# A change to a kernel

A Trainium2 kernel in raw Bass. Each change is traced through the code before it is run; then its result is given, and at the end why.

## The inputs

From the reference program:

~~~python
D_MODEL = 2048
BATCH = 1
SEQ = 512
DEPTH = 1
DEC_BATCH = 8
DEC_SEQ = 4
PAST_LEN = 4096
PAGE_SIZE = 128
D_MIX = D_MODEL
D_GLA = D_MIX // 2
GLA_HEADS = 4
GLA_DK = D_GLA // 2 // GLA_HEADS
GLA_DV = D_GLA // GLA_HEADS
GLA_RANK = 16
GLA_TAU = 16.0
GLA_CHUNK = 64
D_CONV = D_MIX // 4
CONV_W = 3
D_CM = D_MIX // 4
CM_HEADS = 4
CM_HD = D_CM // CM_HEADS
CM_CHUNK = 128
D_FF = ((8 * D_MODEL + 3 * 256 - 1) // (3 * 256)) * 256
EPS = 1e-6
IN_SIZES = (GLA_HEADS * GLA_DK, GLA_HEADS * GLA_DK, D_GLA, D_GLA, GLA_RANK,
            D_CONV, D_CONV, D_CONV, D_CM, D_CM)
D_IN = sum(IN_SIZES)
kernel_name = "hybrid_gla_shortconv_chunkmlp_step"
_drawn_inputs = setup_inputs
def setup_inputs(seed: int = 0) -> dict:
    key = jax.random.key(seed)
    ks = jax.random.split(key, 24)
    nrm = lambda k, s: jax.random.normal(k, s, dtype=jnp.float32)
    return {
        "x_prompt": nrm(ks[0], (BATCH, SEQ, D_MODEL)),
        "x_sample": nrm(ks[1], (DEC_BATCH, DEC_SEQ, D_MODEL)),
        "state_gla": nrm(ks[2], (DEPTH, DEC_BATCH, GLA_HEADS, GLA_DK, GLA_DV)),
        "state_conv": nrm(ks[3], (DEPTH, DEC_BATCH, CONV_W - 1, D_CONV)),
        "norm1_g": 1.0 + 0.05 * nrm(ks[4], (DEPTH, D_MODEL)),
        "w_in": nrm(ks[5], (DEPTH, D_MODEL, D_IN)) * D_MODEL ** -0.5,
        "w_a2": nrm(ks[6], (DEPTH, GLA_RANK, GLA_HEADS * GLA_DK)) * GLA_RANK ** -0.5,
        "b_a": 0.1 * nrm(ks[7], (DEPTH, GLA_HEADS * GLA_DK)),
        "gla_g": 1.0 + 0.05 * nrm(ks[8], (DEPTH, D_GLA)),
        "conv_w": nrm(ks[9], (DEPTH, CONV_W, D_CONV)) * CONV_W ** -0.5,
        "conv_b": 0.01 * nrm(ks[10], (DEPTH, D_CONV)),
        "cm_ln_g": 1.0 + 0.05 * nrm(ks[11], (DEPTH, D_CM)),
        "cm_ln_b": 0.01 * nrm(ks[12], (DEPTH, D_CM)),
        "cm_ws": 0.1 * nrm(ks[13], (DEPTH, CM_HEADS, CM_CHUNK, CM_CHUNK)),
        "cm_bs": 1.0 + 0.1 * nrm(ks[14], (DEPTH, CM_HEADS, CM_CHUNK)),
        "w_out": nrm(ks[15], (DEPTH, D_MIX, D_MODEL)) * D_MIX ** -0.5,
        "norm2_g": 1.0 + 0.05 * nrm(ks[16], (DEPTH, D_MODEL)),
        "w_gate": nrm(ks[17], (DEPTH, D_MODEL, D_FF)) * D_MODEL ** -0.5,
        "w_up": nrm(ks[18], (DEPTH, D_MODEL, D_FF)) * D_MODEL ** -0.5,
        "w_down": nrm(ks[19], (DEPTH, D_FF, D_MODEL)) * D_FF ** -0.5,
        "final_g": 1.0 + 0.05 * nrm(ks[20], (D_MODEL,)),
    }
def setup_inputs(seed=0):
    import zlib
    import numpy as np
    out = dict(_drawn_inputs(seed))
    spreads = {}
    factors = {'gla_g': 3.239, 'conv_b': 8.0, 'cm_ln_b': 5.759, 'cm_bs': 3.194, 'norm2_g': 2.826}
    for name, (base, spread) in spreads.items():
        noise = np.random.default_rng([zlib.crc32(name.encode()), seed]).standard_normal(out[name].shape)
        drawn = base * np.exp(spread * noise) if base else spread * noise
        out[name] = __import__('jax').numpy.asarray(drawn.astype(out[name].dtype))
    for name, factor in factors.items():
        out[name] = (out[name] * factor).astype(out[name].dtype)
    return out
~~~

## The kernel

This version passes the check below. Parts that the changes do not touch are left out, as marked.

~~~python
from contextlib import ExitStack
import concourse.bass as bass
from concourse import mybir
F32 = mybir.dt.float32
F32R = mybir.dt.float32r
I32 = mybir.dt.int32
ALU = mybir.AluOpType
ACT = mybir.ActivationFunctionType
P = 128
D = 2048
KT = D // P
TP = 512
DB, DS = 8, 4
TS = DB * DS
T = TP + TS
QB = P + DS
TH = T // 2
# ... lines 18 to 23 left out
FT = DFF // P
# ... lines 25 to 45 left out
BATCHES = KT // 4
C_B = C_OUT + NP * BATCHES
C_ST = C_B + KT
NS = FT + NCH * BATCHES
HID_FORM = (0, 3, 6, 1, 4, 2, 5)
TAIL = NS - BATCHES
C11, C22, C12, C21 = range(4)
PARTS = ((0, 1), (1, 1), (0, 0), (1, 0))
HELD = TAIL - 1
# ... lines 55 to 77 left out
def mixer_plan():
# ... lines 79 to 84 left out
    order = [piece for c in sorted(plan) for piece in plan[c]]
# ... lines 86 to 94 left out
def build(nc, xT, w_alr, w_in, w_kv, w_kc, w_oa, w_out, w_gu, w_d4, w_d3, vecs, wa2, wm, wsbd, bs, s0, cbuf, ident, tri, maskA, maskS,
          bmask, yT, gla_p, gla_s, conv_o, cmv):
    with ExitStack() as ctx:
# ... lines 98 to 104 left out
        rstd = sb("rstd", [P, T])
# ... lines 106 to 193 left out
        acc = [ctx.enter_context(nc.psum_tensor(f"acc{i}", [P, 2, 512], F32)) for i in range(2)]
        g01 = ctx.enter_context(nc.psum_tensor("g01", [P, 2, 512], F32))
        g23 = ctx.enter_context(nc.psum_tensor("g23", [P, 2, 512], F32))
        g = [g01[:, 0, :], g01[:, 1, :], g23[:, 0, :], g23[:, 1, :]]
        w_11, w_21 = w_raw[:, 0, :], w_raw[:, 1, :]
        pa, pb, pc, pd = acc[1], acc[0], g01, g23
# ... lines 200 to 208 left out
        sq4 = [b.rearrange("p (q t) -> p q t", q=2) for b in (tmp[:, 0, :], tmp[:, 1, :], gate, up)]
# ... lines 210 to 313 left out
        c_read = sem("c_read")
# ... lines 315 to 326 left out
        part_sq = sem("part_sq")
        part_add = sem("part_add")
        std_row = sem("std_row")
        factor = sem("factor")
        factor_copy = sem("factor_copy")
        out_v = sem("out_v")
        out_p = sem("out_p")
        stored = sem("stored")
        plan, order = mixer_plan()
        def number(piece):
            return order.index(piece) + 1
        def parts(kinds, piece):
            return sum(p[0] in kinds for p in order[:number(piece)])
        def landed(c, slot):
            skipped = 0 if c < C_Q else NPQ * NQ if c < C_OUT else NPQ * NQ + NP * BATCHES
            return (c - skipped) * 8 - 8 * (slot % RAW)
        def done_q(n):
            return C_Q + n + 1
        def split_q(n):
            return C_Q + n - 1
        def rhs_kv(idx, j):
            if idx in (0, 3, 5):
                k, a = 2 * j + (idx > 0), int(idx == 5)
                return op_hi[:, k, a * TH:(a + 1) * TH], op_lo[:, k, a * TH:(a + 1) * TH]
            b = T_OF[(1, 2, 4, 6).index(idx)]
            return th[:, b, j, :], tl[:, b, j, :]
        def block_kv(idx):
            return (w_11[:, 0:HQ * P], kv_s[:], kv_s[:], kv_12[:], w_11[:, 0:HQ * P], kv_s[:], kv_22[:])[idx]
        def slot_kv(n):
            return (C_Q + n) % RING
        def done(n):
            return C_ST + n + 1
        def split(n):
# ... lines 360 to 365 stand in the diff
            return C_OUT + n + 1
        def split_a(n):
            return C_OUT + n - 1
        def block_a(idx):
            return (w_11, w_s[:], w_s[:], w_12[:], w_11, w_s[:], w_22[:])[idx]
        def rows(b):
            return trunk[:, 4 * b:4 * b + 4, :].rearrange("p (q r) (t c) -> p q r t c", r=2, t=2)
        def pairs_of(s):
            return PAIRS_H[(s - FT) // BATCHES]
        def other_22(s):
            return FT + 3 <= s < TAIL and s % 2
        def home_22(s):
            return tmp[:].rearrange("p a t -> p (a t)")[:, 0:CH] if other_22(s) else w_22[:]
        def wait_22(engine, s):
            others = sum(bool(other_22(i)) for i in range(s + 1))
            if other_22(s):
                engine.wait_ge(blk_22_in, 16 * others)
            else:
                engine.wait_ge(blk_in[2], 16 * (s + 1 - others))
        def block_of(s, idx):
            return (w_11, w_s[:], w_s[:], w_12[:], w_11 if s <= FT else w_t, w_s[:], home_22(s))[idx]
        def product_at(s, pos):
            return LAST_ORDER[pos] if s == NS - 1 else HELD_ORDER[pos] if s == HELD else pos
        def held_block(s, pos):
            return s == NS - 1 and pos in (6, 8)
        def columns(s):
            return CH if s < FT else 2 * pairs_of(s) * P
        block = ctx.enter_context(nc.Block())
        @block.sync
        def _(sp):
# ... lines 396 to 508 left out
            def load_block(s, j):
# ... lines 510 to 525 left out
                elif j == 2 and FT + 3 < s <= TAIL:
# ... lines 527 to 584 left out
            for s in range(FT + 1, NS):
                for j in (1, 3, 0, 2) if s == FT + 1 else (2, 0, 1, 3) if FT + 3 <= s <= TAIL else (0, 1, 3, 2):
# ... lines 587 to 605 left out
            for i, j in enumerate((3, 2)):
                sp.dma_start(w_raw[:, i, :], w_d4[4 * (HELD - FT - 2 * BATCHES) + j]).then_inc(held_in[i], 16)
# ... lines 608 to 618 left out
        def _(pool):
# ... lines 620 to 635 left out
            for i, a in enumerate((1, 0)):
                pool.wait_ge(factor, i + 1)
                pool.wait_ge(y_scaled, KT + 4 * i)
                for k in range(NV_OUT, KT, 2):
                    y = trunk[:, k:k + 2, a * TH:(a + 1) * TH]
                    nc.gpsimd.tensor_tensor(y_out[a][k // HP][:, k % HP:k % HP + 2, :], y, rstd[:, a * TH:(a + 1) * TH].unsqueeze(1).to_broadcast([P, 2, TH]),
                                            ALU.mult).then_inc(out_p, 1)
        @block.scalar
        def _(act):
# ... lines 645 to 712 left out
            def post(kind, i):
                act.wait_ge(inter, number((kind, i)))
                last = None
                if kind == "var1":
                    last = nc.scalar.activation(two(rstd[:]), g01[:, :, 0:TH], ACT.Sqrt, bias=EPS, scale=1.0 / D)
# ... lines 718 to 720 left out
                elif kind == "z":
# ... lines 722 to 726 left out
                    for j in js:
                        last = nc.scalar.activation(loga[0:rows, j, :], loga[0:rows, j, :], ACT.Exp, scale=-1.0)
# ... lines 729 to 733 left out
                elif kind == "b":
                    w = 4 * (P if i < 4 else TS)
                    nc.scalar.activation(ex_p[:, 0:w], g[0][:, 0:w], ACT.Exp).then_inc(a_to_v, 1)
                    nc.scalar.activation(ex_n[:, 0:w], g[0][:, 0:w], ACT.Exp, scale=-1.0).then_inc(a_to_v, 1)
# ... lines 738 to 747 left out
                elif kind == "var_cm":
                    last = nc.scalar.activation(two(lnb[:]), g23[:, :, 0:TH], ACT.Sqrt, bias=EPS, scale=1.0 / (4 * P))
# ... lines 750 to 762 left out
                elif kind == "on":
                    last = nc.scalar.activation(two(orstd), g01[:, :, 0:TH], ACT.Sqrt, bias=EPS, scale=1.0 / DV)
                if last is None:
                    last = act.nop()
# ... lines 767 to 795 left out
            def mix_block_hi(s, idx):
# ... lines 797 to 801 left out
                if idx == 4:
                    act.wait_ge(acc_free, N_IN)
                    if s:
                        act.wait_ge(ca_read, 4 * (s - 1) + C22 + 1)
                    nc.scalar.copy(pb[:, :, 0:TH], pa[:, :, 0:TH]).then_inc(seeded_a, 1)
                if idx == 5:
                    if s:
                        act.wait_ge(ca_read, 4 * (s - 1) + C12 + 1)
                    else:
                        act.wait_ge(mix_done, KT)
                    nc.scalar.copy(aside[:, :, 1, :], pc[:, :, 0:TH]).then_inc(p5_aside, 1)
# ... lines 813 to 819 left out
            def bank_read_kv(s, piece):
                if s >= 2:
                    act.wait_ge(kv_read, 4 * (s - 2) + piece + 1)
            def seed_d_kv(s):
                side = slice(s % 2, s % 2 + 1)
                bank_read_kv(s, C21)
                nc.scalar.copy(pd[:, side, 0:TH], pb[:, side, 0:TH]).then_inc(seeded_d_kv, 1)
            def kv_block_hi(s, pos):
# ... lines 828 to 831 left out
                if pos == 4:
                    if s == 0:
                        act.wait_ge(acc_free, 5)
                    bank_read_kv(s, C22)
                    nc.scalar.copy(pb[:, side, 0:TH], pa[:, side, 0:TH]).then_inc(seeded_kv, 1)
                if pos == 5:
                    bank_read_kv(s, C12)
                    if s == 0:
                        act.wait_ge(sq_add, KT)
                    nc.scalar.copy(aside[:, side, 1, :], pc[:, side, 0:TH]).then_inc(p5_kv, 1)
# ... lines 842 to 873 left out
            for c in range(C_T, C_OUT):
                act.wait_ge(chunk_done, c + 1)
                if c >= C_OUT - 4:
# ... lines 877 to 883 left out
                    continue
# ... lines 885 to 888 left out
                        post(kind, i)
                if c == OSQ_AT:
                    act.wait_ge(post_v, parts(V_KINDS, ("p", PAIRS - 1)))
                    act.wait_ge(post_a, parts(A_KINDS, ("p", PAIRS - 1)))
                    out_squares(0)
                split_hi(c + 4, c + 4)
                if c == MIX_SINGLE_AT:
                    mix_single_hi()
                if c + 2 in QS_AT:
                    split_s0_hi(QS_AT.index(c + 2))
            def square(src, n):
                if n >= 2:
                    act.wait_ge(hsq_add, n if n < KT else n + 1)
                nc.scalar.activation(tmp[:, n % 2, :], src, ACT.Square).then_inc(hsq_done, 1)
            def residual_out(m):
                act.wait_ge(acc_free, N_IN + m + 1)
                nc.scalar.mul(trunk[:, m, :], hst[:, m % 4, :], vec[:, V_G2 + m:V_G2 + m + 1]).then_inc(xg_done, 1)
            def single_hi(i):
                act.wait_ge(xg_done, 2 * i + 2)
                nc.scalar.copy(sg_hi[:, 0, i, :], xg[:, i, 0, :])
                nc.scalar.copy(sg_hi[:, 1:3, i, :], xg[:, i, 2:4, :]).then_inc(sg_h, 1)
            def last_single_hi(i):
                act.wait_ge(xg_done, KT - 1 + i)
                b = slice(0, 1) if i == 0 else slice(1, 3)
                t = slice(0, 1) if i == 0 else slice(2, 4)
                nc.scalar.copy(sg_hi[:, b, T_LAST, :], xg[:, T_LAST, t, :]).then_inc(sg_h, 1)
            def form_t_hi(f, at, end, made):
                act.wait_ge(chunk_done, C_B if f < 2 else C_ST)
                act.wait_ge(t_made, made)
                nc.scalar.copy(opf_hi[:, f, at:end], xg[:, at:end, T_OF[f], :]).then_inc(t_hi, 1)
# ... lines 919 to 925 stand in the diff
                bank_read(s, C21)
                nc.scalar.copy(pd[:, sides(s), 0:TH], pb[:, sides(s), 0:TH]).then_inc(seeded_d, 1)
            def bank_copy(s, idx):
                act.wait_ge(chunk_done, done(at(s) + idx - 4))
                if idx == 1 and s >= 2 and s - 1 != HELD:
                    seed_d(s - 1)
                if idx == 0 and s == 1:
                    act.wait_ge(chunk_done, done(4))
                    seed_d(0)
                if idx == 4:
                    bank_read(s, C22)
                    nc.scalar.copy(pb[:, sides(s), 0:TH], pa[:, sides(s), 0:TH]).then_inc(seeded, 1)
                if idx == 5:
                    if s == 0:
                        act.wait_ge(h_out, 16 * HK)
                    if s > FT:
                        act.wait_ge(summed, s - FT)
                    else:
                        bank_read(s, C12)
                    to_sbuf(up_sb[:, :, 1, :], pc, s, p5_out)
                if idx == 6:
                    to_sbuf(up_sb[:, :, 0, :], pb, s, u2_out)
            def block_hi(s, idx, copied=False):
                n = at(s) + idx
                if not copied:
                    bank_copy(s, idx)
                which = product_at(s, idx)
                src = block_of(s, which)
                if held_block(s, idx):
                    i = (6, 8).index(idx)
# ... lines 956 to 988 left out
            def part_square(i):
# ... lines 990 to 992 left out
                nc.scalar.activation(sq4[i], part_of(i), ACT.Square).then_inc(part_sq, 1)
            def part_gain(i):
                act.wait_ge(part_sq, i + 1)
# ... lines 996 to 999 left out
            def last_square(q):
                act.wait_ge(y_part, 4 + q)
                nc.scalar.activation(sq4[3][:, q, :], part_of(3)[:, q, :], ACT.Square).then_inc(part_sq, 1)
            def last_gain(q):
                act.wait_ge(part_sq, 4 + q)
# ... lines 1005 to 1060 left out
            def std():
                act.wait_ge(var_done, 1)
                for a, t in enumerate((pc, pd)):
                    last = nc.scalar.activation(rstd[:, a * TH:(a + 1) * TH], t[:, 1, 0:TH], ACT.Sqrt, bias=EPS,
                                                scale=1.0 / D)
                last.then_inc(std_done, 1)
            for s in range(1, NS - 1):
                for idx in range(NP if s != HELD else len(HELD_ORDER)):
                    if s == HELD and idx >= 3:
# ... lines 1070 to 1073 left out
                        continue
# ... lines 1075 to 1090 left out
                    if s > TAIL and idx >= 3:
                        finish(4 * (s - 1 - TAIL) + idx - 3)
            def row_std(a, sums, n):
                act.wait_ge(var_done, n)
                nc.scalar.activation(rstd[:, a * TH:(a + 1) * TH], sums, ACT.Sqrt, bias=EPS, scale=1.0 / D)\
                    .then_inc(std_row, 1)
            def copy_factor(a, bank, n):
                act.wait_ge(factor, n)
                nc.scalar.copy(bank, rstd[:, a * TH:(a + 1) * TH]).then_inc(factor_copy, 1)
# ... lines 1100 to 1119 left out
            act.wait_ge(c_read, 4 * NS + 4 + 2)
# ... lines 1121 to 1125 left out
            row_std(1, pc[:, 1, 0:TH], 2)
            copy_factor(1, pc[:, 0, 0:TH], 1)
# ... lines 1128 to 1132 left out
            row_std(0, pa[:, 0, 0:TH], 3)
            copy_factor(0, pa[:, 1, 0:TH], 2)
        @block.tensor
        def _(pe):
# ... lines 1137 to 1197 left out
            def piece(kind, i):
# ... lines 1199 to 1216 left out
                if kind == "var1":
                    pe.wait_ge(zeroed, 4)
                    pe.wait_ge(sq_add, KT)
                    last = ones_product(g01, rstd[:])
# ... lines 1221 to 1316 left out
            banks = (pa, pc, pb, pa, pb, pc, pd)
            def tile_half(c):
                t, half = tile_of(c), c % 2
                chunk(c, c, t, t, range(HK * half, HK * (half + 1)), half == 0, half == 1)
                for kind, i in plan.get(c, ()):
                    piece(kind, i)
            def kv_product(s, pos):
# ... lines 1324 to 1327 left out
                if idx is None:
                    for bank, m, a in ((pa, 0, 0), (pc, 0, 1), (pb, 1, 1), (pd, 1, 0)):
                        if bank is pc:
# ... lines 1331 to 1351 left out
            for s in range(NQ):
                for pos in range(NPQ):
                    if pos == 0 and s < 2:
                        pe.wait_ge(acc_free, 4)
                    elif pos == 0:
                        pe.wait_ge(kv_read, 4 * (s - 2) + C11 + 1)
                    elif pos == 1 and s < 2:
                        pe.wait_ge(post_a, 1)
                    elif pos == 1:
                        pe.wait_ge(kv_read, 4 * (s - 2) + C12 + 1)
# ... lines 1362 to 1386 left out
            for s in range(BATCHES):
                for idx in range(NP):
# ... lines 1389 to 1394 left out
                    elif idx == 0:
                        pe.wait_ge(ca_read, 4 * (s - 1) + C11 + 1)
                    elif idx == 1 and s:
                        pe.wait_ge(ca_read, 4 * (s - 1) + C12 + 1)
# ... lines 1399 to 1406 left out
                    if s == 0 and idx in (1, 2, 4, 6):
                        pe.wait_ge(ta_rdy, (1, 2, 4, 6).index(idx) + 1)
                    mix_product(s, idx)
            pe.wait_ge(op_rdy, KT + HK)
            with pe.Fori(0, KT // 4) as i:
                for s in range(4):
                    pe.wait_ge(ca_read, 4 * (BATCHES - 1) + (C11, C22)[s % 2] + 1)
# ... lines 1414 to 1443 left out
            def quad(c, n, s, first=False, second=False):
                side = (n // NP) % 2
                for idx in range(NP):
                    ready = None
                    if idx == 0:
                        pe.wait_ge(c_read, s * 4 + C11 + 1)
# ... lines 1450 to 1455 left out
                    elif idx == 1 and not first:
                        pe.wait_ge(c_read, s * 4 + C12 + 1)
# ... lines 1458 to 1465 left out
                    if second and idx == 1:
                        pe.wait_ge(std_done, 1)
                    if first and idx == 1:
                        pe.wait_ge(t_rdy, 6)
                    if first and idx == 2:
                        def ready(j):
                            if j == T_LAST:
                                pe.wait_ge(t_rdy, 7)
                    if first and idx in (3, 5):
                        pe.wait_ge(sg_rdy, T_LAST + 2)
                    if first and idx == 4:
                        pe.wait_ge(t_rdy, 8)
                    if first and idx == 6:
                        pe.wait_ge(t_rdy, 9)
                    if first and idx == 0:
                        pe.wait_ge(hi_ready, C_ST - 1)
                        pe.wait_ge(sg_rdy, 1)
                        nc.tensor.matmul(pd[:, 0, 0:TH], w_hi[:, C_ST % RING, 0:P], form_hi[0][:, 0, :], start=True,
                                         stop=True, skip_group_check=True)
                    product(c + idx, n + idx, (side,), HK, ready=ready)
                    if first and idx == NP - 1:
                        pe.wait_ge(hsq_add, KT + 1)
                        for a, t in enumerate((pc, pd)):
                            last = nc.tensor.matmul(t[:, 1, 0:TH], onesf[:], rstd[:, a * TH:(a + 1) * TH],
                                                    start=True, stop=True, skip_group_check=True)
                        last.then_inc(var_done, 1)
            for q in range(4):
                quad(C_ST + NP * q, NP * q, q, first=q == 0, second=q == 1)
            with pe.Fori(1, FT // 4) as i:
                for q in range(4):
# ... lines 1496 to 1504 stand in the diff
                    pe.wait_ge(u2_out, s + 1)
                elif idx == 5:
                    pe.wait_ge(p5_out, s + 1)
                elif idx == 6:
                    pe.wait_ge(seeded_d, seeds_d(s))
            for s in range(FT, NS - 1):
                ch, b = divmod(s - FT, BATCHES)
                for pos, idx in enumerate(HELD_ORDER if s == HELD else range(NP)):
                    down_wait(s, idx)
                    if b == 0:
                        pe.wait_ge(form_in[idx], 32 * (ch + 1))
                    product(C_ST + at(s) + pos, at(s) + pos, (0, 1), PAIRS_H[ch], 4 * (ch % 2), which=idx)
            def square_sums(out, bufs, start=True, stop=True):
                for i, buf in enumerate(bufs):
                    last = nc.tensor.matmul(out, onesf[:], buf, start=start and i == 0,
                                            stop=stop and i == len(bufs) - 1, skip_group_check=True)
                if stop:
                    last.then_inc(var_done, 1)
            n, read = at(NS - 1), 4 * NS + 4
            h, e, e_held = PAIRS_H[NCH - 1], 4 * ((NCH - 1) % 2), 4 * ((NCH - 2) % 2)
            for pos, idx in enumerate(HELD_ORDER + (3,)):
                down_wait(NS - 1, idx)
                product(C_ST + n + pos, n + pos, (0, 1), h, e, which=idx)
            product(C_ST + n + 6, n + 6, (0,), h, e_held, which=3, ends=False)
            pe.wait_ge(c_read, read + 1)
            pe.wait_ge(part_add, 1)
            square_sums(pc[:, 1, 0:TH], (rstd[:, TH:T],))
            product(C_ST + n + 6, n + 6, (1,), h, e_held, which=3)
            down_wait(NS - 1, 6)
            product(C_ST + n + 7, n + 7, (0, 1), h, e, which=6)
# ... lines 1535 to 1542 stand in the diff
        @block.vector
        def _(dve):
            own, took = Count(), Count()
            def chain(ins):
                ins.then_inc(v_own, 1)
                dve.wait_ge(v_own, own.up())
            def take():
                dve.wait_ge(a_to_v, took.up())
            def f32(ap):
                return ap.bitcast(F32)
            def split_lo(c, slot):
                dve.wait_ge(hi_ready, c - 1)
                nc.vector.tensor_tensor(w_lo[:, slot % RING, :], w_raw[:, slot % RAW, :],
                                        f32(w_hi[:, slot % RING, :]), ALU.subtract).then_inc(lo_ready, 1)
            def op_lo_scaled(k, n, gcol):
                dve.wait_ge(op_h, n)
                nc.vector.scalar_tensor_tensor(out=op_lo[:, k, :], in0=trunk[:, k, :], scalar=vec[:, gcol:gcol + 1],
                                               in1=f32(op_hi[:, k, :]), op0=ALU.mult, op1=ALU.subtract)\
                    .then_inc(op_rdy, 1)
            dve.wait_ge(alr_hi, 1)
            nc.vector.tensor_tensor(alw[:, :, RANK:2 * RANK], al_raw.rearrange("p (k m) -> p k m", k=KT),
                                    f32(alw[:, :, 0:RANK]), ALU.subtract).then_inc(alr_w, 1)
            for k in range(KT):
                op_lo_scaled(k, k + 1, V_G1 + k)
                if k == 1:
                    dve.wait_ge(first_hi, 1)
                    nc.vector.tensor_tensor(w_lo[:, 2, 0:CH // 2], w_raw[:, 0, 0:CH // 2], f32(w_hi[:, 2, 0:CH // 2]),
                                            ALU.subtract).then_inc(first_lo, 1)
                    dve.wait_ge(hi_ready, 1)
                    nc.vector.tensor_tensor(w_lo[:, 2, CH // 2:], w_raw[:, 0, CH // 2:], f32(w_hi[:, 2, CH // 2:]),
                                            ALU.subtract).then_inc(lo_ready, 1)
# ... lines 1574 to 1590 left out
            for k in range(KT):
                dve.wait_ge(sq_done, k + 1)
                if k == 0:
                    nc.vector.tensor_copy(rstd[:], tmp[:, 0, :]).then_inc(sq_add, 1)
                else:
                    dve.wait_ge(sq_add, k)
                    nc.vector.tensor_tensor(rstd[:], rstd[:], tmp[:, k % 2, :], ALU.add).then_inc(sq_add, 1)
# ... lines 1598 to 1611 left out
            def normalised(out, src, rows=P):
                nc.vector.tensor_tensor(out, src[0:rows, :, 0:TH], two(rstd[0:rows, :]), ALU.mult)\
# ... lines 1614 to 1657 left out
            def post(kind, i):
                dve.wait_ge(inter, number((kind, i)))
                last = None
                if kind == "var1":
                    dve.wait_ge(post_a, parts(A_KINDS, (kind, i)))
                    chain(nc.vector.reciprocal(rstd[:], rstd[:]))
                    dve.wait_ge(acc_free, 1)
                    last = nc.vector.tensor_tensor(alr, alr, rstd[0:2 * RANK, :], ALU.mult)
# ... lines 1666 to 1827 left out
                if last is None:
                    last = dve.nop()
# ... lines 1830 to 1862 left out
            def evac(t):
                if t < T_CONV:
# ... lines 1865 to 1867 left out
                    dve.nop().then_inc(v_to_a, 1)
# ... lines 1869 to 1884 left out
                else:
# ... lines 1886 to 1889 left out
                    dve.nop().then_inc(v_to_a, 1)
# ... lines 1891 to 1919 left out
            def kv_outputs(s, piece):
                q, y = s % 2, kv[:, s]
                dve.wait_ge(chunk_done, done_q(NPQ * s + (5, 5, 6, 7)[piece]))
                if piece == C11:
                    nc.vector.tensor_tensor(y[:, 0, 0:TH], pa[:, q, 0:TH], rstd[:, 0:TH], ALU.mult).then_inc(kv_read, 1)
                elif piece == C22:
# ... lines 1926 to 1928 left out
                elif piece == C12:
                    dve.wait_ge(u2_kv, s + 1)
                    nc.vector.tensor_tensor(y[:, 0, TH:T], pc[:, q, 0:TH], aside[:, q, 0, :], ALU.add).then_inc(kv_read, 1)
                    dve.wait_ge(kv_read, 4 * s + C12 + 1)
                    nc.vector.tensor_tensor(y[:, :, TH:T], y[:, :, TH:T],
                                            rstd[:, TH:T].unsqueeze(1).to_broadcast([P, 2, TH]), ALU.mult)\
                        .then_inc(kv_out, 1)
                else:
                    nc.vector.tensor_tensor(y[:, 1, 0:TH], pd[:, q, 0:TH], rstd[:, 0:TH], ALU.mult).then_inc(kv_read, 1)
# ... lines 1938 to 1976 left out
            def mix_outputs(s, piece):
                y = rows(s)
                dve.wait_ge(chunk_done, done_a(NP * s + (3, 4, 5, 6)[piece]))
                if piece == C11:
                    out, bank = y[:, :, 0, 0, :], pa
                elif piece == C22:
                    dve.wait_ge(seeded_da, s + 1)
                    out, bank = y[:, :, 1, 1, :], pb
                elif piece == C12:
                    out, bank = y[:, :, 0, 1, :], pc
# ... lines 1987 to 1989 left out
            def mix_summands(s):
                y = rows(s)
                dve.wait_ge(ca_read, 4 * s + C22 + 1)
# ... lines 1993 to 2010 left out
            for s in range(NQ):
                for pos in range(NPQ):
                    if pos == 1 and s:
                        kv_outputs(s - 1, C11)
                    if pos == 2 and s:
                        kv_outputs(s - 1, C12)
                    if pos == 3 and s:
                        kv_outputs(s - 1, C21)
# ... lines 2019 to 2026 left out
                    if pos == 1 and s:
                        kv_outputs(s - 1, C22)
# ... lines 2029 to 2033 left out
            kv_outputs(NQ - 1, C11)
            dve.wait_ge(kv_read, 4 * (NQ - 1) + C11 + 1)
            dve.nop().then_inc(acc_free, T_CV - 6)
            kv_outputs(NQ - 1, C22)
            dve.wait_ge(kv_read, 4 * (NQ - 1) + C22 + 1)
            dve.nop().then_inc(acc_free, 1)
            split_lo(C_T + 1, C_T + 1)
            kv_outputs(NQ - 1, C12)
            split_lo(C_T + 2, C_T + 2)
            kv_outputs(NQ - 1, C21)
            split_lo(C_T + 3, C_T + 3)
            nc.vector.tensor_tensor(qT[:, 0, :], q_first, rstd[:], ALU.mult)
            nc.vector.tensor_tensor(qT[:, 1:4, :], qT[:, 1:4, :], rstd[:].unsqueeze(1).to_broadcast([P, 3, T]), ALU.mult)
            for c in range(C_T, C_OUT):
                dve.wait_ge(chunk_done, c + 1)
                if c >= C_OUT - 4:
# ... lines 2050 to 2061 left out
                    continue
# ... lines 2063 to 2072 left out
                if c + 2 in QS_AT:
                    split_s0_lo(QS_AT.index(c + 2))
# ... lines 2075 to 2080 left out
            def add_square(n):
# ... lines 2082 to 2084 left out
                nc.vector.tensor_tensor(rstd[:], rstd[:], tmp[:, n % 2, :], ALU.add).then_inc(hsq_add, 1)
# ... lines 2086 to 2115 left out
            def block_lo(s, idx):
                n = at(s) + idx
                src = w_raw[:, (6, 8).index(idx), :] if held_block(s, idx) else block_of(s, product_at(s, idx))
                w, slot = columns(s), (C_ST + n) % RING
                dve.wait_ge(hi_ready, split(n))
                nc.vector.tensor_tensor(w_lo[:, slot, 0:w], src[:, 0:w], f32(w_hi[:, slot, 0:w]), ALU.subtract)\
                    .then_inc(lo_ready, 1)
            def sum_block(s, i):
                w = columns(s)
                if i == 0:
                    dve.wait_ge(blk_in[1], 16 * (s + 1))
                    wait_22(dve, s)
                    if s:
                        dve.wait_ge(lo_ready, split(at(s) - 2))
                    out, x, y, op = w_s, w_21, home_22(s), ALU.add
                elif i == 1:
                    dve.wait_ge(lo_ready, split(at(s) + 1))
                    out, x, y, op = w_s, w_s, w_11, ALU.subtract
                elif i == 2 and s > FT:
                    dve.wait_ge(hid_done, FT)
                    dve.wait_ge(lo_ready, split(at(s - 1) + 4))
                    out, x, y, op = w_t, w_11, w_21, ALU.subtract
                elif i == 2:
                    out, x, y, op = w_11, w_11, w_21, ALU.subtract
                else:
                    dve.wait_ge(blk_in[3], 16 * (s + 1))
                    dve.wait_ge(lo_ready, split(at(s) + 2))
                    out, x, y, op = w_s, w_12, w_s, ALU.subtract
                nc.vector.tensor_tensor(out[:, 0:w], x[:, 0:w], y[:, 0:w], op).then_inc(s_made, 1)
            def summands(s):
                y = rows((s - FT) % BATCHES)
                dve.wait_ge(c_read, 8 + 4 * s + (C21 + 1 if s < TAIL else C22 + 1 if s < NS - 1 else 0))
# ... lines 2148 to 2151 left out
            def outputs(s, piece):
                q, n, up_q = s % 2, at(s), up_sb[:, s % 2]
                b = (s - FT) % BATCHES
                dve.wait_ge(chunk_done, done(n + ((6, 4, 3, 8) if s == NS - 1 else (0, 4, 3, 4) if s == HELD else (3, 4, 5, 6))[piece]))
                if s < FT:
                    if piece == C11:
                        if s == 0:
                            dve.wait_ge(h_out, 16 * HK)
                            dve.wait_ge(std_done, 1)
                            chain(nc.vector.reciprocal(rstd[:], rstd[:]))
                        else:
                            dve.wait_ge(hid_done, s)
                        nc.vector.tensor_tensor(gate[:, 0:TH], pa[:, q, 0:TH], rstd[:, 0:TH], ALU.mult)\
                            .then_inc(c_read, 1)
                    elif piece == C22:
                        dve.wait_ge(p5_out, s + 1)
                        dve.wait_ge(seeded_d, s + 1)
                        nc.vector.tensor_tensor(up[:, TH:T], pb[:, q, 0:TH], up_q[:, 1, :], ALU.add)\
                            .then_inc(c_read, 1)
                    elif piece == C12:
                        dve.wait_ge(u2_out, s + 1)
                        nc.vector.tensor_tensor(gate[:, TH:T], pc[:, q, 0:TH], up_q[:, 0, :], ALU.add)\
                            .then_inc(c_read, 1)
                        dve.wait_ge(c_read, 8 + 4 * s + C12 + 1)
                        nc.vector.tensor_tensor(gu[:, :, TH:T], gu[:, :, TH:T],
                                                rstd[:, TH:T].unsqueeze(1).to_broadcast([P, 2, TH]), ALU.mult)\
                            .then_inc(gate_in, 1)
                    else:
                        nc.vector.tensor_tensor(up[:, 0:TH], pd[:, q, 0:TH], rstd[:, 0:TH], ALU.mult)\
                            .then_inc(c_read, 1)
                    return
                y = rows(b)
                if piece == C11:
                    if s < FT + BATCHES:
                        dve.wait_ge(h_in[b], 16)
                    if s == HELD:
                        dve.wait_ge(seeded, s + 1)
                    nc.vector.tensor_tensor(y[:, :, 0, 0, :], y[:, :, 0, 0, :], pa[:, :, 0:TH], ALU.add)\
                        .then_inc(c_read, 1)
                elif piece == C22 and s == HELD:
                    nc.vector.tensor_tensor(y[:, :, 1, :, :], y[:, :, 1, :, :],
                                            pb[:, :, 0:TH].unsqueeze(2).to_broadcast([P, 2, 2, TH]), ALU.add)\
                        .then_inc(c_read, 1)
                elif piece == C21 and s == HELD:
                    dve.nop().then_inc(c_read, 1)
                elif piece == C22:
                    if s < NS - 1:
                        dve.wait_ge(seeded_d, seeds_d(s))
                    nc.vector.tensor_tensor(y[:, :, 1, 1, :], y[:, :, 1, 1, :], pb[:, :, 0:TH], ALU.add)\
                        .then_inc(c_read, 1)
                elif piece == C12:
                    nc.vector.tensor_tensor(y[:, :, 0, 1, :], y[:, :, 0, 1, :], pc[:, :, 0:TH], ALU.add)\
                        .then_inc(c_read, 1)
                else:
                    nc.vector.tensor_tensor(y[:, :, 1, 0, :], y[:, :, 1, 0, :], pd[:, :, 0:TH], ALU.add)\
                        .then_inc(c_read, 1)
                    if TAIL <= s < NS - 1:
                        dve.wait_ge(c_read, 8 + 4 * s + C21 + 1)
                        dve.nop().then_inc(y_done, 1)
                if s == NS - 1:
                    dve.wait_ge(c_read, 8 + 4 * s + (C12, C22, C11, C21).index(piece) + 1)
                    dve.nop().then_inc(y_part, 1)
            def last_output(q):
                if q == 0:
                    dve.wait_ge(side_done, 1)
                else:
                    dve.wait_ge(chunk_done, done(at(NS - 1) + 8))
                y = rows(BATCHES - 1)[:, q, 1, 0, :]
                nc.vector.tensor_tensor(y, y, pd[:, q, 0:TH], ALU.add).then_inc(c_read, 1)
                dve.wait_ge(c_read, 4 * NS + 8 + q)
                dve.nop().then_inc(y_part, 1)
            def hidden(q):
                dve.wait_ge(gate_act, q + 1)
                dve.wait_ge(c_read, 8 + 4 * q + C21 + 1)
                nc.vector.tensor_tensor(hid[:, 2 * (q % 2):2 * (q % 2) + 2, :], two(gate),
                                        two(up), ALU.mult).then_inc(hid_done, 1)
            def hidden_forms(q):
                dve.wait_ge(hid_h, q // 2 + 1)
# ... lines 2230 to 2236 left out
            nc.vector.memset(rstd[:], 0.0).then_inc(hsq_add, 1)
# ... lines 2238 to 2241 left out
            for s in range(BATCHES):
                for idx in range(NP):
                    if idx == 0 and s:
                        mix_outputs(s - 1, C11)
                    if idx == 1 and s:
                        mix_outputs(s - 1, C12)
                    if idx == 2 and s:
                        mix_outputs(s - 1, C21)
# ... lines 2250 to 2255 left out
                    if idx == 0 and s:
                        mix_outputs(s - 1, C22)
# ... lines 2258 to 2270 left out
            mix_outputs(last, C11)
            split_lo(C_B + 1, C_B + 1)
            mix_outputs(last, C22)
            mix_summands(last)
            split_lo(C_B + 2, C_B + 2)
            mix_outputs(last, C12)
            split_lo(C_B + 3, C_B + 3)
            mix_outputs(last, C21)
            dve.wait_ge(ca_read, 4 * BATCHES)
            for c in range(C_B, C_ST):
# ... lines 2281 to 2283 left out
                if m == KT - 2:
                    dve.wait_ge(acc_free, N_IN + KT - 1)
                    dve.nop().then_inc(c_read, 1)
# ... lines 2287 to 2293 left out
                else:
                    if m == KT - 4:
                        sum_block(0, 0)
                    block_lo(0, m - KT + 4)
                    if m == KT - 3:
                        sum_block(0, 1)
                        sum_block(0, 2)
# ... lines 2301 to 2315 left out
            dve.nop().then_inc(c_read, 7)
            block_lo(0, 3)
            last_single_lo(1)
            last_difference(1, 3, 1, 2)
            last_difference(3, 3, 0, 3)
            last_difference(2, 2, 3, 4)
            form_t_lo(1, T_LAST, HK, 7)
            block_lo(0, 4)
            form_t_lo(2, 0, HK, 8)
            sum_block(0, 3)
            add_square(KT - 3)
            block_lo(0, 5)
            block_lo(0, 6)
            form_t_lo(3, 0, HK, 9)
            add_square(KT - 2)
            add_square(KT - 1)
            block_lo(1, 0)
            sum_block(1, 0)
            block_lo(1, 1)
            sum_block(1, 1)
            sum_block(1, 2)
            block_lo(1, 2)
            block_lo(1, 3)
            sum_block(1, 3)
            block_lo(1, 4)
            block_lo(1, 5)
            outputs(0, C11)
            block_lo(1, 6)
            outputs(0, C22)
            outputs(0, C12)
            outputs(0, C21)
            hidden(0)
            for s in range(2, NS - 1):
# ... lines 2349 to 2359 stand in the diff
                        outputs(s - 1, C22)
                        sum_block(s, 0)
                        if s > TAIL:
                            summands(s - 1)
                    if idx == 1:
                        sum_block(s, 1)
                        sum_block(s, 2)
                    if s == HELD and idx == 2:
                        sum_block(s, 3)
                    if idx == 2 and FT < s <= TAIL:
                        summands(s - 1)
                    if idx == 3 and s != HELD:
                        sum_block(s, 3)
                    if idx == 4 and s <= FT:
                        hidden(s - 1)
                    if idx == 5 and s <= FT and s % 2 == 0:
                        hidden_forms(s - 1)
                    if s > TAIL and idx >= 4:
                        add_square(KT + 4 * (s - 1 - TAIL) + idx - 4)
                    if s > TAIL + 1 and idx == 0:
                        add_square(KT + 4 * (s - 1 - TAIL) - 1)
                    if s == FT + 2 and idx == NP - 1:
                        nc.vector.memset(rstd[:], 0.0).then_inc(hsq_add, 1)
            def add_part(i):
                half = rstd[:, PARTS[i][1] * TH:(PARTS[i][1] + 1) * TH]
                dve.wait_ge(part_sq, i + 1)
                for q in range(2):
                    chain(nc.vector.tensor_tensor(half, half, sq4[i][:, q, :], ALU.add))
            def row_factor(a, n):
                half = rstd[:, a * TH:(a + 1) * TH]
                dve.wait_ge(std_row, n)
                nc.vector.reciprocal(half, half).then_inc(factor, 1)
            def scale(a, bank, ks):
                dve.wait_ge(factor_copy, 2 - a)
                dve.wait_ge(y_scaled, KT - 4)
                for k in ks:
                    y = trunk[:, k:k + 2, a * TH:(a + 1) * TH]
                    nc.vector.tensor_tensor(y_out[a][k // HP][:, k % HP:k % HP + 2, :], y,
                                            bank.unsqueeze(1).to_broadcast([P, 2, TH]), ALU.mult).then_inc(out_v, 1)
            last = NS - 1
            outputs(last - 1, C11)
            block_lo(last, 0)
            outputs(last - 1, C22)
            sum_block(last, 0)
            summands(last - 1)
            add_square(KT + 7)
            outputs(last - 1, C12)
            block_lo(last, 1)
            sum_block(last, 1)
            sum_block(last, 2)
            outputs(last - 1, C21)
            block_lo(last, 2)
            sum_block(last, 3)
            add_square(KT + 8)
            block_lo(last, 3)
            add_square(KT + 9)
            block_lo(last, 4)
            summands(last)
            block_lo(last, 5)
            add_square(KT + 10)
            outputs(last, C12)
            add_square(KT + 11)
            outputs(last, C22)
            block_lo(last, 6)
            dve.wait_ge(hsq_add, 2 * KT - 2)
            add_part(0)
# ... lines 2426 to 2438 stand in the diff
            scale(1, pc[:, 0, 0:TH], (6, 8))
            row_factor(0, 2)
            scale(0, pa[:, 1, 0:TH], range(0, NV_OUT, 2))
INS = ("xT", "w_alr", "w_in", "w_kv", "w_kc", "w_oa", "w_out", "w_gu", "w_d4", "w_d3", "vecs", "wa2", "wm", "wsbd", "bs", "s0", "cbuf",
       "ident", "tri", "maskA", "maskS", "bmask")
OUTS = (("yT", (P, 2, KT, TH)), ("gla_p", (HEADS, DK, DV)), ("gla_s", (HEADS, 2, P, 4 * DV)),
        ("conv_o", (P, 4, 2 + 2 * DB)), ("cmv", (P, 4, TS)))
def kernel(**inputs):
    import numpy as np
    import concourse.bacc as bacc
    from concourse.bass_utils import run_bass_kernel_spmd
    a = {k: np.asarray(x) for k, x in inputs.items()}
    def feature_major(x):
        return x.reshape(x.shape[0], -1, P).transpose(2, 1, 0)
    def tiles(w):
        k, m = w.shape
        return w.reshape(2, k // P // 2, P, m // P, P).transpose(3, 0, 2, 1, 4).reshape(m // P * 2, P, -1)
    x = np.concatenate([a["x_prompt"].reshape(TP, D), a["x_sample"].reshape(TS, D)])
    w = a["w_in"][0]
    parts, at = [], 0
    for n in (HEADS * DK, HEADS * DK, HEADS * DV, HEADS * DV, RANK, 512, 512, 512, 512, 512):
        parts.append(w[:, at:at + n])
        at += n
    wq, wk, wv, wr, wal, wcb, wcc, wch, wcu, wcv = parts
    conv = np.concatenate([y[:, i * P:(i + 1) * P] for i in range(4) for y in (wcc, wch, wcb)], axis=1)
    win = tiles(np.concatenate([wq, wcv, conv, wcu, wr], axis=1))
    wo = a["w_out"][0].reshape(KT, P, D)[MIX_ORDER].reshape(D, D)
    def blocks(w):
        k, m = w.shape
        return w.reshape(k // (2 * P), 2, P, m // P, P).transpose(3, 1, 2, 0, 4).reshape(m // P * 2, P, -1)
    kv = np.concatenate([wk, wv], axis=1)
# ... lines 2470 to 2525 left out
~~~

## The check

Each version is built for the chip and then run in the instruction-level simulator with its race detector on. The run must end, and the outputs must be finite and agree with the reference within bounds. A version can fail by a data race, a semaphore race, a deadlock, NaN or inf, wrong values, a read of memory that it has not written, or a refusal by the build. The simulator fills memory that was never written with NaN and refuses most reads of bytes that still belong to an earlier tile. The race detector takes semaphore waits and drains, with what follows from them, as order. Queue order serves between TensorE's matmuls and transposes, except in the row-tile case below; on another engine it does not order a compute instruction's write after an earlier compute instruction's read, whatever the distance. It also counts as data races, when nothing orders them, two engines on one PSUM bank and 32-partition quadrant, reads included; two matmuls from different row tiles of one tiling mode into one bank and quadrant; and two Pool instructions in which different Q7 cores both read or both write the same 16 partitions, the cores being counted from each operand's start partition. A wait on an engine's compute instruction covers its earlier compute instructions. Most reads of SBUF or PSUM bytes last written under another tensor's name are refused, padding included.

## Change 1, to the kernel above

~~~diff
--- before.py
+++ after.py
@@ -360,6 +360,8 @@
             return C_ST + n - 1
         def at(s):
             return NP * s - (len(LAST_ORDER) - NP if s > HELD else 0)
+        def read_at(s, piece):
+            return 4 * s + 8 + ((C11, C12, C22, C21).index(piece) if s == HELD else piece) + 1
         def seeds_d(s):
             return s + 1 - (s > HELD)
         def done_a(n):
@@ -919,7 +921,7 @@
             def sides(s):
                 return slice(s % 2, s % 2 + 1) if s < FT else slice(0, 2)
             def bank_read(s, piece):
-                act.wait_ge(c_read, 4 * s + piece + (1 if s < FT else 5))
+                act.wait_ge(c_read, 4 * s + piece + 1 if s < FT else read_at(s - 1, piece))
             def to_sbuf(out, bank, s, ready):
                 nc.scalar.copy(out[:, sides(s)], bank[:, sides(s), 0:TH]).then_inc(ready, 1)
             def seed_d(s):
@@ -1496,9 +1498,9 @@
                     quad(i * (4 * NP) + (C_ST + NP * q), NP * q, i * 4 + q)
             def down_wait(s, idx):
                 if idx == 0:
-                    pe.wait_ge(c_read, 4 * s + C11 + 5)
+                    pe.wait_ge(c_read, read_at(s - 1, C11))
                 elif idx == 1:
-                    pe.wait_ge(c_read, 4 * s + C12 + 5)
+                    pe.wait_ge(c_read, read_at(s - 1, C12))
                 elif idx == 2:
                     pe.wait_ge(seeded, s + 1)
                 elif idx == 4:
@@ -1535,8 +1537,8 @@
             product(C_ST + n + 8, n + 8, (0,), h, e_held, which=6, ends=False).then_inc(side_done, 1)
             product(C_ST + n + 8, n + 8, (1,), h, e_held, which=6)
             pe.wait_ge(c_read, read + 3)
-            pe.wait_ge(part_add, 2)
-            square_sums(pa[:, 0, 0:TH], (rstd[:, 0:TH],), stop=False)
+            pe.wait_ge(part_sq, 3)
+            square_sums(pa[:, 0, 0:TH], (rstd[:, 0:TH], sq4[2][:, 0, :], sq4[2][:, 1, :]), stop=False)
             for q in range(2):
                 pe.wait_ge(part_sq, 4 + q)
                 square_sums(pa[:, 0, 0:TH], (sq4[3][:, q, :],), start=False, stop=q == 1)
@@ -2349,11 +2351,21 @@
                 for idx in range(NP if s != HELD else len(HELD_ORDER)):
                     if idx == 0:
                         outputs(s - 1, C11)
-                    if idx == 1:
+                    if idx == 1 and s != TAIL:
                         outputs(s - 1, C12)
-                    if idx == 2:
+                    if idx == 2 and s != TAIL:
                         outputs(s - 1, C21)
                     block_lo(s, idx)
+                    if s == TAIL and idx < 2:
+                        if idx == 0:
+                            sum_block(s, 0)
+                            outputs(s - 1, C12)
+                        else:
+                            sum_block(s, 1)
+                            outputs(s - 1, C22)
+                            outputs(s - 1, C21)
+                            sum_block(s, 2)
+                        continue
                     if idx == 0:
                         if s >= 3 and s % 2 and s <= FT + 1:
                             hidden_t_lo(s - 2)
@@ -2426,13 +2438,10 @@
             add_part(1)
             dve.nop().then_inc(part_add, 1)
             block_lo(last, 7)
+            block_lo(last, 8)
             row_factor(1, 1)
             outputs(last, C11)
-            scale(1, pc[:, 0, 0:TH], (0,))
-            block_lo(last, 8)
-            add_part(2)
-            dve.nop().then_inc(part_add, 1)
-            scale(1, pc[:, 0, 0:TH], (2,))
+            scale(1, pc[:, 0, 0:TH], (0, 2))
             last_output(0)
             scale(1, pc[:, 0, 0:TH], (4,))
             last_output(1)
~~~

### Trace

1. Hunks in order.
 - New `read_at(s, piece)`: a `c_read` value, with its own piece order for `HELD`.
 - ACT `bank_read`: `read_at(s - 1, piece)` for `s >= FT`.
 - PE `down_wait`, idx 0 and 1: the same helper (banks pa, pc).
 - PE tail: `part_sq >= 3` replaces `part_add >= 2`; `sq4[2]` becomes two more moving operands summed into pa[:,0].
 - DVE loop at `s == TAIL`: outputs of `HELD` reordered around `sum_block`, then `continue`.
 - DVE tail: `block_lo(last, 8)` moves ahead of `row_factor(1, 1)`; `add_part(2)` and its `part_add` nop go; scale columns 0 and 2 merge.

2. Arithmetic of `read_at`. C11, C22, C12, C21 are 0 to 3. For an ordinary s it gives 4s+8+piece+1. The old wait in `bank_read(s)` was 4s+piece+5 = 4(s-1)+8+piece+1, which is equal. The conditional parses as `(4*s + piece + 1) if s < FT else read_at(...)`, so the s < FT arm is unchanged. For `HELD` the values are C11 +1, C12 +2, C22 +3, C21 +4 over base 4·HELD+8.

3. Does DVE read in that order? With s = TAIL, s-1 = HELD. At idx 0, `outputs(s - 1, C11)` comes first, then block_lo(0), sum_block(0), `outputs(s - 1, C12)`. At idx 1 come block_lo(1), sum_block(1), C22, C21, sum_block(2). The order is C11, C12, C22, C21, exactly the tuple. At s = HELD the reads of HELD-1 go C11, C22, C12, C21, and at TAIL+1 the reads of TAIL do too, the natural numbering. The final section reads NS-2 as C11, C22, C12, C21, also natural.

4. Other printed waits on `c_read` near HELD. `summands(HELD)` waits 8+4s+C21+1, all four reads, still at idx 2 of TAIL after C21. The `y_done` wait is for `TAIL <= s`. The last batch counts from 4NS+4 with its own order C12, C22, C11; its base is unchanged because HELD still contributes four increments, the C21 one through `dve.nop()`. A nop can fire before an earlier engine instruction completes; is C22's read covered when +4 appears? Readers wait either +3 or all four. If the nop fired before C22 ended, +3 could be met by the wrong increment. Before the change C12 and the waits of block_lo(1) and sum_block(1) stood between C22 and the nop; now C22 stands right next to it. Printed code just before the nop: `dve.wait_ge(chunk_done, done(n + 4))`, already true.

5. This adjacency needs following. `outputs(HELD, C22)` is a `tensor_tensor` with `.then_inc(c_read, 1)`; next is `outputs(HELD, C21)`, a wait already satisfied, then `dve.nop().then_inc(c_read, 1)`. The PSUM page of the Trainium skill states that a nop is a sequencer instruction, whose increment can fire while earlier engine work is in flight. Count +3 could then arrive from the nop while C22 still reads pb, and ACT's `bank_read(TAIL, C22)` could start `nc.scalar.copy(pb..., pa...)`. Against that stands the check's own rule: "A wait on an engine's compute instruction covers its earlier compute instructions." Under it the nop's increment follows C22. The kernel elsewhere leans on this: where order before a nop is wanted it adds a wait, as in `dve.wait_ge(c_read, 8 + 4 * s + C21 + 1)` before the `y_done` nop. That habit makes the missing wait suspicious.

6. What did the old order guarantee at this nop? C21's nop followed C12, block_lo(1), sum_block(1), sum_block(2). `sum_block(1)` waits `lo_ready` for block_lo(1), which follows C22 and C12 on DVE's in-order queue, so those two had finished. The old nop was thus ordered by semaphore. Now the waits before it cover C11, sum_block(0), C12 and block_lo(1), but neither sum_block(1) nor C22. The consumer `bank_read(TAIL, C22)` wants 4·HELD+11: base+1 from C11, +1 C12, then C22 or the nop. Two different increments could meet that wait if the nop is not held behind C22.

7. Does the rest of the printed code show nops used without a preceding wait? In `evac`, `dve.nop().then_inc(v_to_a, 1)` has hidden neighbours. `dve.nop().then_inc(c_read, 7)` has hidden lines before it. `kv_outputs(NQ - 1, C11)` is followed by `dve.wait_ge(kv_read, ...)` and then the nop. In `add_part`, `chain` waits before the nop. In `last_output`, a wait precedes the nop. Every visible nop that signals completion of an engine instruction has a wait. The changed pair is the exception: the nop itself signals nothing, but it shares the semaphore with an unfinished read.

8. Other TAIL ordering. sum_block(0) now runs before C22. It writes w_s after `lo_ready, split(at(s) - 2)`; at(TAIL) = at(HELD)+5, so this is HELD position 3, after whose block_lo w_s is free. sum_block(2) still waits `split(at(s - 1) + 4)`, position 4, for w_t. C12 waits position 3 and C22 position 4; neither depends on TAIL's blocks. The `continue` skips nothing that idx 0 or 1 of TAIL would have run except the reordered calls. No cycle appears.

9. PE tail. `part_sq` 3 means `part_square(2)` has filled gate. rstd[:,0:TH] last changes in the squares; DVE waits `hsq_add, 2 * KT - 2` = 30 before add_part(0), and PE's `part_add >= 1` follows it. Parts 0 and 1 touch only column half 1, and part 2 was half 0. The sum rstd + sq4[2] + sq4[3] is complete. C11's read of pa is closed by `c_read >= read + 3`. The operand form matches `sq4[3]`. No printed line rewrites gate after that.

10. DVE tail. block_lo(last, 8) needs `hi_ready` from ACT. If ACT's hi for position 8 stood after `copy_factor(1, ...)`, DVE and ACT would lock. The placing is in lines left out between 1100 and 1132; `block_hi(8)` needs position 4, done before C22's read, and its held block loaded, so an early place looks feasible. This remains open.

11. Weighing. The counts, weights, sums and accumulations hold. The riskiest place is the C21 nop directly behind C22 on one semaphore, where `bank_read(TAIL, C22)` waits for the third increment. The skill's nop statement makes this a wait that either increment can meet; the check's coverage rule concerns the engine's waited instruction and may excuse it. A semaphore race is the likeliest failure, with the hidden ACT order as a lesser deadlock risk. Since the nop adjacency is new and unguarded, the forecast leans narrowly to the semaphore race.

Verdict before the run: it fails with a semaphore race (chance of passing: 45 in 100).

### Result

The version failed with a semaphore race.

~~~text
SemaphoreRace: Activation (I-4371) waits for semaphore $212 c_read >= 263, which can be met by DVE (I-20750) (incremented it to 263) and also by DVE (I-20752) (incremented it to 264): on hardware the wait may pass after either.
~~~

## Trying a fix

Step 6 found this fault: Activation's `bank_read(TAIL, C22)` waits for 4·63+8+3 = 263. DVE I-20750, the C22 addition, raises `c_read` to 263; I-20752, the unguarded C21 nop, to 264. The nop needs a wait for C22's increment.

~~~diff
--- before.py
+++ after.py
@@ -2196,4 +2196,5 @@
                         .then_inc(c_read, 1)
                 elif piece == C21 and s == HELD:
+                    dve.wait_ge(c_read, read_at(s, C22))
                     dve.nop().then_inc(c_read, 1)
                 elif piece == C22:
~~~

DVE now issues the nop only after `c_read` reaches 263, so the uncounted increment to 264 follows the counted ones. All earlier increments are DVE's own, so the new wait adds no cycle and changes no count. The remaining risk is the early `block_lo(last, 8)`, whose matching Activation split stands in left-out lines and could deadlock; its placement before `copy_factor(1, ...)` is likely. Chance of passing: 85 in 100.

The patched version passed the check.

The run confirms the cause, and the patch cures the fault: the nop now follows C22's increment. DVE's later instructions now also wait until C22 has finished; the reorder stays. The patched version was not run on a chip. The forecast for the early `block_lo(last, 8)` rested on a guess at left-out lines; no deadlock showed, though no run tested that hunk alone. No other place to mend shows in the printed lines.

## Why change 1 failed

The deciding rule is on the PSUM page of the Trainium skill, and the message agrees: a nop's increment waits for the dispatch of earlier work, not for its completion.

In the passing kernel, the `lo_ready` wait in `sum_block(1)` on `block_lo(1)` stood between C22 and the nop, so the reads of C22 and C12 had ended.

A chip would be exposed: ACT could overwrite pb while DVE still reads it (not run on a chip).

The trace in hindsight. The trace's forecast was right. Step 6 decided it: the waits before the nop no longer cover C22.

Step 4: "Readers wait either +3 or all four" is false: `down_wait` also waits for +1 and +2 through `read_at(s - 1, C11)` and `read_at(s - 1, C12)`.

Step 5: "Under it the nop's increment follows C22" is false: the message shows the nop's increment unordered with C22's. Step 11's "may excuse it" falls with it.

Step 10's deadlock doubt rested on left-out ACT lines; the patched version keeps that move of `block_lo(last, 8)` and passed the check.

To carry over. When a reorder places a nop that increments a semaphore behind an engine instruction incrementing the same one, and another engine waits for the value in between, check that the nop is still ordered. It must come after the instruction's increment, through an explicit drain or a wait on that instruction or on a later one of its engine, or after the other engine's wait.
